# A change to a kernel

A Trainium2 kernel in raw Bass. Each change is traced through the code before it is run; then its result is given, and at the end why.

## The inputs

From the reference program:

~~~python
D_MODEL = 1024
BATCH = 1
SEQ = 512
DEPTH = 2
N_MIXERS = 2
N_A_LAYERS = (DEPTH + 1) // 2
N_B_LAYERS = DEPTH // 2
HEAD_DIM = 64
ATTN_SCALE = HEAD_DIM ** -0.5
A_DILATED = ((128, 1), (512, 4), (2048, 16))
A_N_GROUPS = 3
A_HEADS_PER_GROUP = D_MODEL // HEAD_DIM
A_HEADS = A_N_GROUPS * A_HEADS_PER_GROUP
A_GROUP_WIDTH = A_HEADS_PER_GROUP * HEAD_DIM
A_IN_COLS = A_N_GROUPS * 3 * A_GROUP_WIDTH
B_HEADS = D_MODEL // HEAD_DIM
B_WIDTH = B_HEADS * HEAD_DIM
B_IN_COLS = 3 * B_WIDTH + B_HEADS
Q_BLOCK = 128
REL_BUCKETS = 32
REL_MAX_DIST = 2048
N_GROUPS = 4
EXPERTS_PER_GROUP = 4
N_EXPERTS = N_GROUPS * EXPERTS_PER_GROUP
EXPERT_FF = D_MODEL // 4
TOP_K_IN_GROUP = 2
EPS = 1e-6
NEG_INF = -1e30
DEPTH_2 = 1
SSM_WIDTH = D_MODEL // 2
SSM_GROUP_SIZE = 16
SSM_GROUPS = SSM_WIDTH // SSM_GROUP_SIZE
SSM_STATE = 64
DT_MIN = 1e-3
DT_MAX = 1e-1
POOL_WIDTH = D_MODEL // 2
POOL_WINDOWS = (2, 4, 8, 16)
POOL_GROUPS = len(POOL_WINDOWS)
_drawn_inputs = setup_inputs
def setup_inputs(seed=0):
    out = dict(first_inputs(seed))
    for name, value in second_inputs(seed + 1).items():
        if name != "x":
            out[name + "_2"] = value
    return out
def setup_inputs(seed=0):
    import zlib
    import numpy as np
    out = dict(_drawn_inputs(seed))
    spreads = {}
    factors = {'norm_mix': 8.0,
     'norm_ffn': 4.099,
     'rel_bias': 4.679,
     'a_q_norm': 8.0,
     'a_k_norm': 8.0,
     'b_f_bias': 8.0,
     'b_q_norm': 8.0,
     'b_k_norm': 8.0,
     'router_group_b': 8.0,
     'router_expert_b': 8.0,
     'b_in_2': 40.01,
     'ssm_log_dt_2': 46.904,
     'ssm_lam_re_2': 64.0,
     'ssm_lam_im_2': 44.152,
     'ssm_b_re_2': 62.744,
     'ssm_b_im_2': 64.0,
     'ssm_c_re_2': 62.552,
     'ssm_c_im_2': 63.672,
     'ssm_b_glu_2': 64.0,
     'norm_g_2': 8.0,
     'ssm_d_2': 2.771,
     'ssm_w_glu_2': 7.877,
     'pool_scale_2': 8.0}
    for name, (base, spread) in spreads.items():
        noise = np.random.default_rng([zlib.crc32(name.encode()), seed]).standard_normal(out[name].shape)
        drawn = base * np.exp(spread * noise) if base else spread * noise
        out[name] = __import__('jax').numpy.asarray(drawn.astype(out[name].dtype))
    for name, factor in factors.items():
        out[name] = (out[name] * factor).astype(out[name].dtype)
    return out
~~~

## The kernel

This version passes the check below. Parts that the changes do not touch are left out, as marked.

~~~python
from contextlib import ExitStack
import numpy as np
import concourse.bass as bass
from concourse import mybir
F32 = mybir.dt.float32
F32R = mybir.dt.float32r
ALU = mybir.AluOpType
ACT = mybir.ActivationFunctionType
AX = mybir.AxisListType.X
P = 128
SEQ = 512
D = 1024
KT = D // P
TB = SEQ // P
HD = 64
HEADS = D // HD
PAIRS = HEADS // 2
GROUPS = 3
DILATION = (1, 4, 16)
N_EXP = 16
# ... lines 21 to 28 left out
DIAG = (384, 256, 64)
DIAG_AT = (0, 384, 640)
# ... lines 31 to 33 left out
SP_ = 64
ST = SG * SP_ // P
CH = 8
# ... lines 37 to 51 left out
    order = [("w_ada0", n) for n in range(16)]
# ... lines 53 to 60 left out
    def moe(layer):
        def expert(e):
            return [(f"w_{x}{layer}", 2 * e + n) for n in range(2) for x in ("gate", "up")]
        found = []
        for e in range(N_EXP):
            found += expert(e)
            if e % EPG == 0 and e:
                found += [(f"w_down{layer}", KT * (e // EPG - 1) + n) for n in range(KT)]
        return found + [(f"w_down{layer}", KT * 3 + n) for n in range(KT)]
# ... lines 70 to 77 left out
class Lane:
    def __init__(self, sem):
        self.sem, self.count, self.steps, self.reached = sem, 0, [], {}
    def wait(self, marks):
        for mark in marks:
            if mark is None:
                continue
            sem, value = mark
            if self.reached.get(sem.name, 0) < value:
                self.reached[sem.name] = value
                self.steps.append((None, (sem, value), {}, None))
    def do(self, instruction, *args, after=(), signal=True, **kw):
        self.wait(after)
        if not signal:
            self.steps.append((instruction, args, kw, None))
            return None
        self.count += 1
        self.steps.append((instruction, args, kw, (self.sem, 1)))
        return (self.sem, self.count)
    def last(self):
        return (self.sem, self.count) if self.count else None
    def play(self, engine):
        for instruction, args, kw, inc in self.steps:
            if instruction is None:
                engine.wait_ge(args[0], args[1])
            elif inc is None:
                instruction(*args, **kw)
            else:
                instruction(*args, **kw).then_inc(*inc)
class Rotation:
    def __init__(self, tiles):
        self.tiles, self.users, self.n = tiles, [[] for _ in tiles], -1
    def take(self):
        self.n += 1
        i = self.n % len(self.tiles)
        users, self.users[i] = self.users[i], []
        return i, self.tiles[i], users
    def used(self, i, *marks):
        self.users[i] += marks
def build(nc, a, out):
    ctx = ExitStack()
    with ctx:
        def sb(name, shape, dt=F32):
            return ctx.enter_context(nc.sbuf_tensor(name, shape, dt))
        def sem(name):
            return ctx.enter_context(nc.semaphore(name))
        bank = [ctx.enter_context(nc.psum_tensor(f"bank{i}", [P, 512], F32)) for i in range(8)]
        pe, act, dve, pool = (Lane(sem(f"{n}_done")) for n in ("pe", "act", "dve", "pool"))
        sp = Lane(sem("sp_unused"))
        V, S, T, G = nc.vector, nc.scalar, nc.tensor, nc.gpsimd
        dma_count = {}
        def dma(lane, engine, dst, src, s, after=()):
            lane.wait(after)
            dma_count[s.name] = dma_count.get(s.name, 0) + 16
            lane.steps.append((engine.dma_start, (dst, src), {}, (s, 16)))
            return (s, dma_count[s.name])
        def everything():
            return [lane.last() for lane in (pe, act, dve, pool)]
        def phase():
            marks = everything()
            for lane in (pe, act, dve, pool):
                lane.wait(marks)
        mul, add, sub = ALU.mult, ALU.add, ALU.subtract
        x = sb("x", [P, KT, SEQ])
        h_high = sb("h_high", [P, KT, SEQ], F32R)
        h_low = sb("h_low", [P, KT, SEQ], F32R)
# ... lines 144 to 151 left out
        mod = sb("mod", [P, 2, 48])
# ... lines 153 to 184 left out
        s_cols, s_const, s_x, s_bias, s_scratch, s_out = (sem(n) for n in (
            "columns_loaded", "constants_loaded", "x_loaded", "bias_rows", "scratch_moved", "out_stored"))
        cols_in = dma(sp, nc.sync, cols[:, :], a["cols"], s_cols)
        for dst, src in ((ident, "ident"), (halves, "halves"), (ones, "ones")):
# ... lines 189 to 191 left out
        order = weight_order()
        loaded, splits = [], []
# ... lines 194 to 196 left out
        def load_next():
            assert len(loaded) < SLOTS or len(loaded) - SLOTS in consumed
            name, unit = order[len(loaded)]
            i, tile, users = slots.take()
            loaded.append((i, tile, dma(sp, nc.sync, tile, a[name][unit], slot_sem[i], users)))
        consumed = set()
        split_n = [0, 0]
        def split_next():
# ... lines 205 to 216 left out
            high, low = w_high[:, j, :], w_low[:, j, :]
            m = act.do(S.activation, high, tile, ACT.Copy, after=[arrived, *high_free[j]])
            m = dve.do(V.tensor_tensor, low, tile, high.bitcast(F32), sub, after=[m, *high_free[j]])
            high_free[j] = []
            slots.used(i, m)
            consumed.add(n)
            splits.append((j, high, low, m))
        used_n = [0]
        def next_unit(name, unit):
            n = used_n[0]
            assert order[n] == (name, unit), (order[n], name, unit)
            used_n[0] += 1
            return n
        def matmuls(steps, after):
            pe.wait(after)
            for n, (o, w, m, start, stop) in enumerate(steps):
                mark = pe.do(T.matmul, o, w, m, start=start, stop=stop, signal=n == len(steps) - 1)
            return mark
        def transposes(steps, after):
            pe.wait(after)
            for n, (o, i) in enumerate(steps):
# ... lines 238 to 248 stand in the diff
                self.low = low.rearrange("p (k n) -> p k n", n=P)
            def times(self, o, moving, after=(), cols=range(KT), first=True, last=True, final=True):
                pe.wait([self.ready, *after])
                steps = []
                for n, k in enumerate(cols):
                    high, low, mark = moving(n)
                    pe.wait([mark])
                    for q, (w, m) in enumerate(((self.low, high), (self.high, low), (self.high, high))):
                        start = first and n == 0 and q == 0
                        stop = last and n == len(cols) - 1 and q == 2
                        end = n == len(cols) - 1 and q == 2
                        done = pe.do(T.matmul, o, w[:, k, :], m, start=start, stop=stop, signal=end)
                if final:
                    high_free[self.j] = [done]
                return done
        def linear(name, unit, moving, o, after):
            return Unit(name, unit).times(o, moving, after)
        def halve(value, high, low, after, dst_free=(), engine=None):
            m = act.do(S.activation, high, value, ACT.Copy, after=[*after, *dst_free])
            lane, e = engine or (dve, V)
            return lane.do(e.tensor_tensor, low, value, high.bitcast(F32), sub, after=[m, *dst_free])
# ... lines 270 to 280 left out
        def ada_unit(layer, unit, banks, products=ada_prod, multiplier=(pool, G)):
# ... lines 282 to 296 left out
            si, part, su = ada_sum.take()
# ... lines 298 to 302 left out
        def ada_finish(keep=0):
            if len(ada_pending) <= keep:
                return None
            bi, b, users = ada_pending[0][2].take()
            todo, ada_pending[:] = ada_pending[:len(ada_pending) - keep], ada_pending[len(ada_pending) - keep:]
            for n, (layer, unit, banks, si, part, m) in enumerate(todo):
                done = matmuls([(b[:, n:n + 1], part[:, :], ones[:, 0:1], True, True)], [m, const_in, *users])
                ada_sum.used(si, done)
            for n, (layer, unit, banks, si, part, m) in enumerate(todo):
                mark = dve.do(V.tensor_tensor, mod[:, layer, unit:unit + 1], b[:, n:n + 1],
                              col("b_ada", 48 * layer + unit), add, after=[done])
            todo[0][2].used(bi, mark)
            return mark
# ... lines 316 to 322 left out
        class Norm:
            def __init__(self):
                self.waiting, self.n = None, 0
# ... lines 326 to 343 left out
            def apply(self, weight, shift, after, h_free=()):
                inverse = self.scale()
# ... lines 346 to 364 left out
        def modulated(layer, half, norm, sums, after):
            sc = mod[:, layer, 24 * half + 8:24 * half + 16]
            m = dve.do(V.scalar_tensor_tensor, scale_in[:, :], sc, 1.0, col(norm, 8 * layer, 8),
                       add, mul, after=after)
            return sums.apply(lambda k: scale_in[:, k:k + 1],
                              lambda k: mod[:, layer, 24 * half + k:24 * half + k + 1], [m, *after])
# ... lines 371 to 374 left out
        mixed = cut(8704, [PAIRS, SEQ])
        bias2 = Rotation([cut(12800 + 1024 * i, [2, SEQ]) for i in range(2)])
        O = cut(14848, [2, GROUPS, SEQ])
        m_rows = cut(17920, [GROUPS, SEQ])
        d_rows = cut(19456, [GROUPS, SEQ])
# ... lines 380 to 396 left out
            def __init__(self, layer, g, f, side, banks, h_in):
                self.layer, self.g, self.f, self.side = layer, g, f, side
                self.banks, self.h_in, self.ready, self.pending = banks, h_in, [], []
                self.unit = self.bank = None
# ... lines 401 to 422 left out
                def finish():
                    summed = matmuls([(bank[2][:, :], halves[:, :], tile[:, :], True, True)],
                                     [squared, *norm_free])
                    sq.used(i, summed)
                    e = inverse_root(HD, summed)
                    m = dve.do(V.scalar_tensor_tensor, buf[:, c, :], raw,
                               gain[:, 2 * layer + c:2 * layer + c + 1], rs[:, :], mul, mul,
                               after=[e, gain_ready, *qk_free[side]])
                    rs_free[:] = [m]
                    raws.used(ri, m)
                    self.ready.append(m)
# ... lines 434 to 436 left out
        out_free, o_free, rows_free, mixed_done = [], [[], []], [], []
        def attention(layer, g, f, side, proj):
# ... lines 439 to 473 left out
            def logits(c, hh):
# ... lines 475 to 485 left out
                for i, k0, w, at in places:
                    bias, marks = bias_of(hh, i, k0, w)
# ... lines 488 to 509 left out
            def turn(c, hh):
                pi, pt, places, powed = cells[c, hh]
                squares = [(i, k0 + s, at + s) for i, k0, w, at in places for s in range(0, w, P)]
                bi, b, users = tr_banks.take()
# ... lines 514 to 524 left out
            def values(c, hh):
# ... lines 526 to 535 left out
                if c == len(chunks) - 1 and hh == 1:
                    o = O[:, f % 2, g, :] if layer == 0 else mixed[:, f, :]
                    mark = dve.do(V.tensor_copy, grouped(o, g), straight(bank[7][:, :], g),
# ... lines 539 to 561 left out
            def widen_all():
                widened.extend(widen(src) for src in ((stat_m, stat_d) if layer == 0 else (stat_d,)))
            def rows():
                if layer == 0:
                    row_marks.append(spread(widened[0], m_rows[:, g, :]))
                    row_marks.append(spread(widened[1], d_rows[:, g, :]))
                    return
                i, b, done = spread(widened[0], None)
                vi, inverse, vu = vals.take()
                m = dve.do(V.reciprocal, inverse[:, :], b[:, :], after=[done, *vu])
                tr_banks.used(i, m)
                m = dve.do(V.tensor_tensor, mixed[:, f, :], mixed[:, f, :], inverse[:, :], mul,
                           after=[m, o_done[0]])
                vals.used(vi, m)
                mixed_done.append(m)
            def merge():
                if layer == 1 or g < GROUPS - 1:
                    return
# ... lines 580 to 612 stand in the diff
            for at in range(6):
                for c, step in ((at - gap - 1, values), (at - gap, turn), (at - 1, powers), (at, logits)):
                    if 0 <= c < n:
                        for hh in range(2):
                            if step is powers and gap == 1:
                                continue
                            stages[at].append(lambda c=c, hh=hh, step=step: step(c, hh))
                            if step is logits and gap == 1:
                                stages[at].append(lambda c=c, hh=hh: powers(c, hh))
            stages[1 if gap == 2 else 0].append(v_turn)
            stages[n + 1].insert(0, widen_all)
            stages[n + 2].append(rows)
            stages[n + 2].append(merge)
            return stages
        proj_banks = Rotation([bank[0], bank[1]])
        o_done, stats_done, row_marks, pair_bias, deferred = {}, [None], [], {}, []
        cq_ready, head_rows = [None], {}
        def attend(layer, todo, h_in, extra):
            ln_and_exp()
# ... lines 632 to 643 stand in the diff
                    if stages:
                        for step in stages.pop(0):
                            step()
                    for finish in proj.pending:
                        finish()
                    proj.pending = []
                    proj.half(c, 1)
                    extra(n, c)
                    if deferred:
                        deferred.pop(0)()
                    if stages:
                        for step in stages.pop(0):
                            step()
                assert not stages
# ... lines 658 to 700 stand in the diff
                return bass.AP(flat, at + 2 * f * 704, [[1, rows], [704, 2], [1, width]])
            ti, tile, after = bias2.take()
            dma(act, S, tile[:, :, 0:256], diagonals(DIAG_AT[0], P, 256), s_table, [stored, cleared, *after])
            m = dma(act, S, tile[:, :, 256:384], diagonals(DIAG_AT[1], P, P), s_table)
            for q in range(4):
                m = dma(act, S, tile[32 * q:32 * q + 32, :, 480 - 32 * q:512 - 32 * q],
# ... lines 707 to 733 stand in the diff
            first = cut(at + 180, [4])
            lg = cut(at + 192, [TB, 20])
            small = {n: cut(at + 272 + 16 * i, [TB, 4]) for i, n in enumerate(
                ("ge", "oh", "es", "oh1", "oh2", "tmp"))}
            one = {n: cut(at + 400 + 4 * i, [TB]) for i, n in enumerate(
                ("gmax", "gsum", "gw", "best", "m1", "m2", "w1", "w2"))}
            quad = cut(at + 448, [TB, 4, 4])
            gates = cut(at + 512, [TB, N_EXP])
            gate_t = cut(at + 576, [SEQ])[0:16, :]
            router_rows = cut(at + 1088, [SEQ])[0:20, :]
            silu = Rotation([cut(at + 1600 + 512 * i, [SEQ]) for i in range(6)])
# ... lines 745 to 827 stand in the diff
                spread_ = matmuls([(rb[:, :], ident[0:16, e:e + 1].broadcast_to([16, P]), gate_t,
                                    True, True)], [rows[0], *ru])
                for n, (si, st, m) in enumerate(parts):
                    m = dve.do(V.tensor_tensor, st, st, rb[:, :], mul, after=[spread_, m])
                    banks.used(ri, m)
                    high, low = (t[side][:, at + n, :] for t in (hid_high, hid_low))
                    m = halve(st, high, low, [m], hid_free[side], (pool, G))
                    silu.used(si, m)
                    hid_ready[side, at + n] = (high, low, m)
            def down(q):
                for n in range(KT):
                    i, b, users = banks.take()
                    done = linear(f"w_down{layer}", KT * q + n, lambda k: hid_ready[q % 2, k],
                                  b[:, :], users)
                    m = dve.do(V.scalar_tensor_tensor, x[:, n, :], b[:, :], mod[:, layer, 40 + n:41 + n],
                               x[:, n, :], mul, add, after=[done])
                    banks.used(i, m)
# ... lines 845 to 856 stand in the diff
        h_in = modulated(1, 0, "norm_mix", sums, [])
# ... lines 858 to 864 stand in the diff
            for k in range(KT):
                high, low, mark = h_in[k]
                pe.wait([mark])
                for part, (w, v) in enumerate(((f_low, high), (f_high, low), (f_high, high))):
                    done = pe.do(T.matmul, b[0:16, :], w[:, k, 0:16], v, start=k == 0 and part == 0,
                                 stop=k == KT - 1 and part == 2, signal=k == KT - 1 and part == 2)
            m = dve.do(V.tensor_scalar, z, b[0:16, :],
                       cols[0:16, COLS["f_bias"][0]:COLS["f_bias"][1]], None, add, after=[done])
            m2 = dve.do(V.scalar_tensor_tensor, lf, z, -1.0, z, mul, ALU.max, after=[m])
            e = act.do(S.activation, lf, lf, ACT.Exp, scale=-1.0, after=[m2])
            e = act.do(S.activation, lf, lf, ACT.Ln, bias=1.0, after=[e])
            m = dve.do(V.scalar_tensor_tensor, lf, z, 0.0, lf, ALU.min, sub, after=[e])
            m2 = dve.do(V.memset, one_row, 1.0)
            cum_done[0] = dve.do(V.tensor_tensor_scan, cum, one_row, lf, 0.0, mul, add, after=[m, m2])
            tr_banks.used(i, m)
        def turn_decay():
            i, b, users = tr_banks.take()
            done = transposes([(b[:, 16 * t:16 * t + 16], cum[:, P * t:P * t + P]) for t in range(TB)],
# ... lines 883 to 886 left out
        def decay_rows(e):
            i, b, users = tr_banks.take()
            done = matmuls([(b[:, :], ident[0:16, e:e + 1].broadcast_to([16, P]), cum, True, True)],
                           [cum_done[0], *users])
            head_rows[e] = act.do(S.activation, table[:, e, :], b[:, :], ACT.Copy, scale=-1.0,
                                  after=[done])
            tr_banks.used(i, head_rows[e])
        cum_done = [None]
        f_high, f_low = w_router_high, w_router_low
        m = act.do(S.activation, f_high[:, :, 0:16], f_w, ACT.Copy, after=[f_in])
        f_in = dve.do(V.tensor_tensor, f_low[:, :, 0:16], f_w, f_high[:, :, 0:16].bitcast(F32), sub,
                      after=[m])
        def more_decay(n, c):
            if n == 0 and c == 0:
                forget()
            if n == 0 and c == 1:
                turn_decay()
                for e in range(4):
                    decay_rows(e)
# ... lines 906 to 916 stand in the diff
            at[0] += int(np.prod(shape))
            return v
        ua, za, ub, zb = (take(4, SEQ) for _ in range(4))
        ga, gb = cut(8192, [8, SEQ]), cut(12288, [8, SEQ])
        ca_re, ca_im = take(ST, 9, SC), take(ST, 9, SC)
        toep = take(SG, P)
        bt = toep.rearrange("p (r s) n -> p r s n", r=2)
        bt_re, bt_im = bt[:, 0], bt[:, 1]
# ... lines 925 to 927 left out
        work = at[0]
        s_ssm = sem("ssm_loaded")
        bre_t, bim_t, cre_t, cim_t = (take(ST, SC) for _ in range(4))
        for dst, src in ((bre_t, "b_re"), (bim_t, "b_im"), (cre_t, "c_re"), (cim_t, "c_im")):
            ssm_in = dma(pool, G, dst, a[src], s_ssm)
        def c(fn, *args, after=(), **kw):
            return dve.do(fn, *args, after=[dve.last(), *after], **kw)
        m = act.do(S.activation, par["dt"], col("log_dt", 0, ST), ACT.Exp)
# ... lines 936 to 944 left out
        for name, turn_, shift in (("sin", 0.0, 0.0), ("cos", 0.25, np.pi / 2)):
# ... lines 946 to 954 left out
            dve.wait([m])
# ... lines 956 to 1001 left out
        for src, dst in ((ba_re, bt_re), (ba_im, bt_im)):
# ... lines 1003 to 1011 left out
        for q in range(SG // 4):
            for par_ in range(2):
                i, b, users = r.take()
                steps = []
                for j in range(2):
                    g = 4 * q + 2 * j + par_
                    s_, rows = g // 2, slice(SP_ * (g % 2), SP_ * (g % 2) + SP_)
# ... lines 1019 to 1029 left out
        stored = dma(pool, G, tap_dram, taps, s_taps, [taps_in])
        phase()
        pool.wait([stored])
        act.wait([stored])
        dve.wait([stored])
# ... lines 1035 to 1039 left out
        h_in = sums.apply(lambda k: col("norm_g", k), None, [])
        def project_in(n, dst, func, permuted=False, after=()):
# ... lines 1042 to 1054 left out
        stored = dma(pool, G, u_dram, ua.rearrange("p t (i c) -> p t i c", i=CH), s_u, ua_in)
# ... lines 1056 to 1083 left out
        for dst, turned, bks in ((w_re, bt_re, (0, 1, 3, 4)), (w_im, bt_im, (5, 6, 7, 2))):
# ... lines 1085 to 1094 left out
        banks2.users = [[w_done] for _ in banks2.users]
# ... lines 1096 to 1100 left out
        c(V.tensor_tensor, tw1, w_re, rot_re, mul, after=[w_done])
# ... lines 1102 to 1106 left out
        for s_ in range(ST):
# ... lines 1108 to 1138 left out
        stored = dma(pool, G, y_dram, y_sb, s_y, [y_out])
# ... lines 1140 to 1154 left out
        for gi, win in enumerate(POOL_WINDOWS):
            cur, span, flip = ub[:, gi, :], 1, 0
            while span < win:
                dst = (sums_a if flip == 0 else sums_b)[:, gi, :]
                m1 = c(V.tensor_tensor, dst[:, span:], cur[:, span:], cur[:, 0:SEQ - span], add,
# ... lines 1160 to 1167 left out
        dve.wait([y_in])
        act.wait([y_in])
# ... lines 1170 to 1184 left out
        for gi in range(4):
# ... lines 1186 to 1191 left out
            dve.wait([m])
# ... lines 1193 to 1196 left out
        for u in range(2):
            unit = Unit("w_glu", u)
# ... lines 1199 to 1215 left out
        yb_in = [(h_high[:, 4 + t, :], h_low[:, 4 + t, :],
                  halve(tc_[:, t, :], h_high[:, 4 + t, :], h_low[:, 4 + t, :], [yb_ready])) for t in range(4)]
        phase()
        merged = []
        for u in range(4):
            done_u = {}
            for name, src, gate in (("w_branch_a", ya_in, ga), ("w_branch_b", yb_in, gb)):
                unit = Unit(name, u)
                for j in range(2):
                    n = 2 * u + j
                    i, b, users = banks2.take()
                    done = unit.times(b[:, :], lambda k: src[k], users, range(4 * j, 4 * j + 4),
                                      final=j == 1)
                    m = dve.do(V.tensor_tensor, gate[:, n, :], gate[:, n, :], b[:, :], mul, after=[done])
                    banks2.used(i, m)
                    done_u[name, j] = m
            for j in range(2):
                n = 2 * u + j
                m = pool.do(G.tensor_tensor, ga[:, n, :], ga[:, n, :], gb[:, n, :], add,
# ... lines 1235 to 1241 stand in the diff
                       mul, mul, after=[inverse])
            stored = dma(act, S, out[:, k, :], x[:, k, :], s_out, [m])
        act.wait([stored, x_in])
        block = ctx.enter_context(nc.Block())
        @block.sync
        def _(engine):
            sp.play(engine)
        @block.tensor
# ... lines 1250 to 1260 left out
def bucket_rows():
    onehot = np.zeros((32, 704), np.float32)
    masked = np.zeros((16, 704), np.float32)
# ... lines 1264 to 1285 left out
def kernel(**inputs):
# ... lines 1287 to 1312 left out
    arr["first"] = np.tile(np.array([4, 3, 2, 1], np.float32), (P, 1))
# ... lines 1314 to 1318 left out
    for layer in range(2):
# ... lines 1320 to 1359 left out
~~~

## The check

Each version is built for the chip and then run in the instruction-level simulator with its race detector on. The run must end, and the outputs must be finite and agree with the reference within bounds. A version can fail by a data race, a semaphore race, a deadlock, NaN or inf, wrong values, a read of memory that it has not written, or a refusal by the build. The simulator fills memory that was never written with NaN and refuses most reads of bytes that still belong to an earlier tile. The race detector takes semaphore waits and drains, with what follows from them, as order. Queue order serves between TensorE's matmuls and transposes, except in the row-tile case below; on another engine it does not order a compute instruction's write after an earlier compute instruction's read, whatever the distance. It also counts as data races, when nothing orders them, two engines on one PSUM bank and 32-partition quadrant, reads included; two matmuls from different row tiles of one tiling mode into one bank and quadrant; and two Pool instructions in which different Q7 cores both read or both write the same 16 partitions, the cores being counted from each operand's start partition. A wait on an engine's compute instruction covers its earlier compute instructions. Most reads of SBUF or PSUM bytes last written under another tensor's name are refused, padding included.

## Change 1, to the kernel above

~~~diff
--- before.py
+++ after.py
@@ -238,11 +238,11 @@
                 mark = pe.do(T.transpose, o, i, ident[:i.shape[0], :i.shape[0]], signal=n == len(steps) - 1)
             return mark
         class Unit:
-            def __init__(self, name, unit):
+            def __init__(self, name, unit, ahead=2):
                 n = next_unit(name, unit)
                 while split_n[0] <= n:
                     split_next()
-                while sum(x is not None for x in splits[n + 1:]) < 2 and split_n[0] < len(order):
+                while sum(x is not None for x in splits[n + 1:]) < ahead and split_n[0] < len(order):
                     split_next()
                 self.j, high, low, self.ready = splits[n]
                 self.high = high.rearrange("p (k n) -> p k n", n=P)
@@ -580,33 +580,32 @@
                 marks, row_marks[:] = list(row_marks), []
                 top, part = merge_tmp[:, 0, :], merge_tmp[:, 1, :]
                 def step(*args, after=()):
-                    return pool.do(G.tensor_tensor, *args, after=[pool.last(), *after])
-                m = dve.do(V.tensor_tensor, top, m_rows[:, 0, :], m_rows[:, 1, :], ALU.max,
-                           after=[*marks, *rows_free])
-                m = dve.do(V.tensor_tensor, top, top, m_rows[:, 2, :], ALU.max, after=[m])
-                subs = [step(m_rows[:, j, :], m_rows[:, j, :], top, sub, after=[m])
-                        for j in range(GROUPS)]
-                def finish():
+                    return dve.do(V.tensor_tensor, *args, after=[dve.last(), *after])
+                step(top, m_rows[:, 0, :], m_rows[:, 1, :], ALU.max, after=[*marks, *rows_free])
+                step(top, top, m_rows[:, 2, :], ALU.max)
+                for j in range(GROUPS):
+                    m = step(m_rows[:, j, :], m_rows[:, j, :], top, sub)
+                def exponentials():
                     for j in range(GROUPS):
-                        e = act.do(S.activation, m_rows[:, j, :], m_rows[:, j, :], ACT.Exp,
-                                   after=[subs[j]])
+                        e = act.do(S.activation, m_rows[:, j, :], m_rows[:, j, :], ACT.Exp, after=[m])
+                    deferred.append(lambda: combine(e))
+                def combine(e):
+                    for j in range(GROUPS):
                         step(d_rows[:, j, :], d_rows[:, j, :], m_rows[:, j, :], mul, after=[e])
                         if j:
-                            total = step(d_rows[:, 0, :], d_rows[:, 0, :], d_rows[:, j, :], add)
+                            step(d_rows[:, 0, :], d_rows[:, 0, :], d_rows[:, j, :], add)
+                    dve.do(V.reciprocal, d_rows[:, 0, :], d_rows[:, 0, :], after=[dve.last()])
                     for j in range(GROUPS):
                         dst = top if j == 0 else part
                         step(dst, O[:, f % 2, j, :], m_rows[:, j, :], mul, after=[o_marks[j]])
                         if j:
                             step(top, top, part, add)
-                    deferred.append(lambda: last(total))
-                def last(total):
-                    inverse = dve.do(V.reciprocal, d_rows[:, 0, :], d_rows[:, 0, :], after=[total])
-                    m = step(mixed[:, f, :], top, d_rows[:, 0, :], mul, after=[inverse])
+                    m = step(mixed[:, f, :], top, d_rows[:, 0, :], mul)
                     rows_free[:] = [m]
                     o_free[f % 2] = [m]
                     mixed_done.append(m)
                 o_marks = dict(o_done)
-                deferred.append(finish)
+                deferred.append(exponentials)
             stages = [[] for _ in range(6)]
             n = len(chunks)
             gap = 1 if n == 3 else 2
@@ -632,12 +631,33 @@
             stages = []
             for n, (g, f) in enumerate([*todo, (None, None)]):
                 if g is None:
-                    for stage in stages:
+                    mixed_in = []
+                    ada_finish()
+                    def mixed_halves(pairs):
+                        for k in pairs:
+                            m = halve(mixed[:, k, :], h_high[:, k, :], h_low[:, k, :],
+                                      [mixed_done[k], projected])
+                            mixed_in.append((h_high[:, k, :], h_low[:, k, :], m))
+                    started = []
+                    def start_unit(n, part):
+                        if part == 0:
+                            started.append((Unit(f"w_out{layer}", n, 2 - n), *proj_banks.take()))
+                        unit, bi, b, users = started[n]
+                        cols_ = range(4) if part == 0 else range(4, KT - 1)
+                        unit.times(b[:, :], lambda k: mixed_in[cols_[k]], users, cols_, part == 0,
+                                   False, False)
+                    projected = pe.last()
+                    mixed_halves(range(PAIRS - 1))
+                    for n, stage in enumerate(stages):
                         for step in stage:
                             step()
+                        if n < 4:
+                            start_unit(n // 2, n % 2)
                     while deferred:
                         deferred.pop(0)()
-                    break
+                    mixed_halves([PAIRS - 1])
+                    mixed_done.clear()
+                    return lambda k: mixed_in[k], started
                 proj = Projector(layer, g, f, n % 2, proj_banks, h_in)
                 for c in range(3):
                     proj.half(c, 0)
@@ -658,43 +678,35 @@
                 for finish in proj.pending:
                     finish()
                 stages = attention(layer, g, f, n % 2, proj)
-        def project_out(name, x_gate, src, banks, after=()):
+        def project_out(name, x_gate, src, banks, started=()):
             sums = Norm()
             for n in range(KT):
-                i, b, users = banks.take()
-                done = linear(name, n, src, b[:, :], [*users, *after])
+                if n < len(started):
+                    unit, i, b, users = started[n]
+                    done = unit.times(b[:, :], lambda k: src(KT - 1), [], [KT - 1], first=False)
+                else:
+                    i, b, users = banks.take()
+                    done = linear(name, n, src, b[:, :], users)
                 if x_gate is None:
                     m = dve.do(V.tensor_tensor, x[:, n, :], x[:, n, :], b[:, :], add, after=[done])
                 else:
                     m = dve.do(V.scalar_tensor_tensor, x[:, n, :], b[:, :], x_gate(n), x[:, n, :], mul,
                                add, after=[done])
-                banks.used(i, m)
+                if n >= len(started):
+                    banks.used(i, m)
                 sums.feed(n, m)
             return sums
-        def mixed_halves():
-            turned = []
-            for f in range(PAIRS):
-                m = halve(mixed[:, f, :], h_high[:, f, :], h_low[:, f, :], [mixed_done[f], pe.last()])
-                turned.append((h_high[:, f, :], h_low[:, f, :], m))
-            mixed_done.clear()
-            return lambda k: turned[k]
         but2 = [bank[i] for i in (0, 1, 3, 4, 5, 6, 7)]
+        but01 = [bank[i] for i in (3, 4, 5, 6, 7)]
         onehot = cut(8704, [704])[0:32, :]
         masked = cut(8704 + 704, [704])[0:16, :]
         rel = cut(8704 + 1408, [48])[0:32, :]
         diag = cut(8704 + 1472, [704])[0:16, :]
         for dst, src in ((onehot, "onehot"), (masked, "masked"), (rel, "rel_bias")):
             bias_in = dma(pool, G, dst, a[src], s_bias)
-        for g in range(GROUPS):
-            w = slice(DIAG_AT[g], DIAG_AT[g] + DIAG[g])
-            done = matmuls([(bank[3 + g][0:16, 0:DIAG[g]], rel[:, 16 * g:16 * g + 16], onehot[:, w],
-                             True, True)], [bias_in])
-            diag_done = dve.do(V.tensor_tensor, diag[:, w], bank[3 + g][0:16, 0:DIAG[g]], masked[:, w],
-                               add, after=[done, bias_in])
         for tile in bias2.tiles:
             cleared = pool.do(G.memset, tile[:, :, 384:512], NEG)
         diag_dram = a["diag_scratch"]
-        stored = dma(pool, G, diag_dram, diag, s_bias, [diag_done])
         flat = diag_dram.tensor
         def load_bias(f):
             def diagonals(at, rows, width):
@@ -707,27 +719,33 @@
                         diagonals(DIAG_AT[2], 32, 32), s_table)
             pair_bias[f] = (ti, tile, m)
         s_table = sem("bias_tile_loaded")
-        load_bias(0)
         sums = Norm()
         for n in range(16):
             ada_unit(0, n, proj_banks, first_prod, (pool, G) if n % 3 == 0 else (dve, V))
             if n >= KT:
                 sums.feed(n - KT, x_in)
             mod_ready = ada_finish(0 if n == 15 else 1) or None
-        h_in = modulated(0, 0, "norm_mix", sums, [mod_ready, diag_done])
+        for g in range(GROUPS):
+            w = slice(DIAG_AT[g], DIAG_AT[g] + DIAG[g])
+            done = matmuls([(bank[3 + g][0:16, 0:DIAG[g]], rel[:, 16 * g:16 * g + 16], onehot[:, w],
+                             True, True)], [bias_in])
+            diag_done = dve.do(V.tensor_tensor, diag[:, w], bank[3 + g][0:16, 0:DIAG[g]], masked[:, w],
+                               add, after=[done, bias_in])
+        stored = dma(pool, G, diag_dram, diag, s_bias, [diag_done])
+        load_bias(0)
+        h_in = modulated(0, 0, "norm_mix", sums, [mod_ready])
         ada_left = [(0, n) for n in range(16, 48)] + [(1, n) for n in range(48)]
         def more_ada(n, c):
             ada_finish()
             for _ in range(min(ADA_AFTER[n % GROUPS][c], len(ada_left))):
                 ada_unit(*ada_left.pop(0), proj_banks)
-        attend(0, [(g, f) for f in range(PAIRS) for g in range(GROUPS)], h_in, more_ada)
-        mod_ready = ada_finish() or dve.last()
-        sums = project_out("w_out0", lambda n: mod[:, 0, 16 + n:17 + n], mixed_halves(),
-                           Rotation(but2), everything())
-        phase()
+        src, started = attend(0, [(g, f) for f in range(PAIRS) for g in range(GROUPS)], h_in, more_ada)
+        attended = everything()
+        sums = project_out("w_out0", lambda n: mod[:, 0, 16 + n:17 + n], src, Rotation(but01), started)
         w_router_high = sb("w_router_high", [P, KT, 20], F32R)
         w_router_low = sb("w_router_low", [P, KT, 20], F32R)
-        def moe(layer, sums):
+        moe_done = []
+        def moe(layer, sums, beside=()):
             at = 0
             router_w = cut(at, [KT, 20])
             router_b = cut(at + 160, [20])
@@ -745,83 +763,85 @@
             s_router = sem(f"router{layer}_loaded")
             for dst, src in ((router_w, a[f"w_router{layer}"]), (router_b, a[f"b_router{layer}"]),
                              (first, a["first"])):
-                router_in = dma(pool, G, dst, src, s_router)
+                router_in = dma(pool, G, dst, src, s_router, attended)
             h_in = modulated(layer, 1, "norm_ffn", sums, [router_in])
             rh = act.do(S.activation, w_router_high[:, :, :], router_w, ACT.Copy, after=[router_in])
             rl = dve.do(V.tensor_tensor, w_router_low[:, :, :], router_w,
                         w_router_high[:, :, :].bitcast(F32), sub, after=[rh])
-            pe.wait([rl])
-            for k in range(KT):
-                high, low, mark = h_in[k]
-                pe.wait([mark])
-                for q, (w, m) in enumerate(((w_router_low, high), (w_router_high, low),
-                                            (w_router_high, high))):
-                    done = pe.do(T.matmul, bank[3][0:20, :], w[:, k, :], m, start=k == 0 and q == 0,
-                                 stop=k == KT - 1 and q == 2, signal=k == KT - 1 and q == 2)
-            m = act.do(S.activation, router_rows, bank[3][0:20, :], ACT.Copy, after=[done])
-            routed = transposes([(bank[3][:, 20 * t:20 * t + 20], router_rows[:, P * t:P * t + P])
-                                 for t in range(TB)], [m])
+            def router_logits():
+                pe.wait([rl])
+                for k in range(KT):
+                    high, low, mark = h_in[k]
+                    pe.wait([mark])
+                    for q, (w, m) in enumerate(((w_router_low, high), (w_router_high, low),
+                                                (w_router_high, high))):
+                        done = pe.do(T.matmul, bank[3][0:20, :], w[:, k, :], m, start=k == 0 and q == 0,
+                                     stop=k == KT - 1 and q == 2, signal=k == KT - 1 and q == 2)
+                return act.do(S.activation, router_rows, bank[3][0:20, :], ACT.Copy, after=[done])
             def b3(v, n=4):
                 return v.unsqueeze(2).broadcast_to([P, TB, n])
             def d(fn, *args, after=(), **kw):
                 return dve.do(fn, *args, after=[dve.last(), *after], **kw)
-            d(V.tensor_tensor, lg, bank[3][:, 0:80].rearrange("p (t n) -> p t n", t=TB),
-              router_b.unsqueeze(1).broadcast_to([P, TB, 20]), add, after=[routed, router_in])
-            lgg, lge = lg[:, :, 0:4], lg[:, :, 4:20].rearrange("p t (g e) -> p t g e", g=4)
-            d(V.tensor_reduce, one["gmax"], lgg, AX, ALU.max)
-            m = d(V.tensor_tensor, small["tmp"], lgg, b3(one["gmax"]), sub)
-            e = act.do(S.activation, small["ge"], small["tmp"], ACT.Exp, after=[m])
-            d(V.tensor_reduce, one["gsum"], small["ge"], AX, add, after=[e])
-            d(V.reciprocal, one["gw"], one["gsum"])
-            def pick(dst, values, best):
-                d(V.tensor_reduce, best, values, AX, ALU.max)
-                d(V.tensor_tensor, small["tmp"], values, b3(best), ALU.is_equal)
-                d(V.tensor_tensor, small["tmp"], small["tmp"],
-                  first.unsqueeze(1).broadcast_to([P, TB, 4]), mul)
-                d(V.tensor_reduce, one["best"], small["tmp"], AX, ALU.max)
-                return d(V.tensor_tensor, dst, small["tmp"], b3(one["best"]), ALU.is_equal)
-            pick(small["oh"], small["ge"], one["gmax"])
-            d(V.tensor_tensor, quad, lge, small["oh"].unsqueeze(3).broadcast_to([P, TB, 4, 4]), mul)
-            d(V.tensor_reduce, small["es"], quad.rearrange("p t g e -> p t e g"), AX, add)
-            pick(small["oh1"], small["es"], one["m1"])
-            d(V.scalar_tensor_tensor, small["es"], small["oh1"], -3.0e38, small["es"], mul, add)
-            pick(small["oh2"], small["es"], one["m2"])
-            m = d(V.tensor_tensor, one["w2"], one["m2"], one["m1"], sub)
-            e = act.do(S.activation, one["w2"], one["w2"], ACT.Exp, after=[m])
-            d(V.tensor_scalar, one["w1"], one["w2"], 1.0, None, add, after=[e])
-            d(V.reciprocal, one["w1"], one["w1"])
-            d(V.tensor_tensor, one["w1"], one["w1"], one["gw"], mul)
-            d(V.tensor_tensor, one["w2"], one["w2"], one["w1"], mul)
-            d(V.tensor_tensor, small["oh1"], small["oh1"], b3(one["w1"]), mul)
-            d(V.tensor_tensor, small["oh2"], small["oh2"], b3(one["w2"]), mul)
-            d(V.tensor_tensor, small["oh1"], small["oh1"], small["oh2"], add)
-            m = d(V.tensor_tensor, gates.rearrange("p t (g e) -> p t g e", g=4),
-                  small["oh"].unsqueeze(3).broadcast_to([P, TB, 4, 4]),
-                  small["oh1"].unsqueeze(2).broadcast_to([P, TB, 4, 4]), mul)
-            gates_ready = m
+            def route(logits_in):
+                routed = transposes([(bank[3][:, 20 * t:20 * t + 20], router_rows[:, P * t:P * t + P])
+                                     for t in range(TB)], [logits_in])
+                d(V.tensor_tensor, lg, bank[3][:, 0:80].rearrange("p (t n) -> p t n", t=TB),
+                  router_b.unsqueeze(1).broadcast_to([P, TB, 20]), add, after=[routed, router_in])
+                lgg, lge = lg[:, :, 0:4], lg[:, :, 4:20].rearrange("p t (g e) -> p t g e", g=4)
+                d(V.tensor_reduce, one["gmax"], lgg, AX, ALU.max)
+                m = d(V.tensor_tensor, small["tmp"], lgg, b3(one["gmax"]), sub)
+                e = act.do(S.activation, small["ge"], small["tmp"], ACT.Exp, after=[m])
+                d(V.tensor_reduce, one["gsum"], small["ge"], AX, add, after=[e])
+                d(V.reciprocal, one["gw"], one["gsum"])
+                def pick(dst, values, best):
+                    d(V.tensor_reduce, best, values, AX, ALU.max)
+                    d(V.tensor_tensor, small["tmp"], values, b3(best), ALU.is_equal)
+                    d(V.tensor_tensor, small["tmp"], small["tmp"],
+                      first.unsqueeze(1).broadcast_to([P, TB, 4]), mul)
+                    d(V.tensor_reduce, one["best"], small["tmp"], AX, ALU.max)
+                    return d(V.tensor_tensor, dst, small["tmp"], b3(one["best"]), ALU.is_equal)
+                pick(small["oh"], small["ge"], one["gmax"])
+                d(V.tensor_tensor, quad, lge, small["oh"].unsqueeze(3).broadcast_to([P, TB, 4, 4]), mul)
+                d(V.tensor_reduce, small["es"], quad.rearrange("p t g e -> p t e g"), AX, add)
+                pick(small["oh1"], small["es"], one["m1"])
+                d(V.scalar_tensor_tensor, small["es"], small["oh1"], -3.0e38, small["es"], mul, add)
+                pick(small["oh2"], small["es"], one["m2"])
+                m = d(V.tensor_tensor, one["w2"], one["m2"], one["m1"], sub)
+                e = act.do(S.activation, one["w2"], one["w2"], ACT.Exp, after=[m])
+                d(V.tensor_scalar, one["w1"], one["w2"], 1.0, None, add, after=[e])
+                d(V.reciprocal, one["w1"], one["w1"])
+                d(V.tensor_tensor, one["w1"], one["w1"], one["gw"], mul)
+                d(V.tensor_tensor, one["w2"], one["w2"], one["w1"], mul)
+                d(V.tensor_tensor, small["oh1"], small["oh1"], b3(one["w1"]), mul)
+                d(V.tensor_tensor, small["oh2"], small["oh2"], b3(one["w2"]), mul)
+                d(V.tensor_tensor, small["oh1"], small["oh1"], small["oh2"], add)
+                m = d(V.tensor_tensor, gates.rearrange("p t (g e) -> p t g e", g=4),
+                      small["oh"].unsqueeze(3).broadcast_to([P, TB, 4, 4]),
+                      small["oh1"].unsqueeze(2).broadcast_to([P, TB, 4, 4]), mul)
+                return m
+            gates_ready = [None]
             banks = Rotation([bank[i] for i in (0, 1, 4, 5, 6, 7)])
             rows = [None]
             def gate_rows():
                 done = transposes([(bank[3][0:16, P * t:P * t + P], gates[:, t, :]) for t in range(TB)],
-                                  [gates_ready])
+                                  [gates_ready[0]])
                 rows[0] = act.do(S.activation, gate_t, bank[3][0:16, :], ACT.Copy, after=[done])
             hid_ready = {}
             hid_free = [[], []]
             sums = Norm()
-            def expert(e):
+            def products(e, n):
+                gi, gb, gu = banks.take()
+                g_done = linear(f"w_gate{layer}", 2 * e + n, lambda k: h_in[k], gb[:, :], gu)
+                si, st, su = silu.take()
+                s_ = act.do(S.activation, st, gb[:, :], ACT.Silu, after=[g_done, *su])
+                banks.used(gi, s_)
+                ui, ub, uu = banks.take()
+                u_done = linear(f"w_up{layer}", 2 * e + n, lambda k: h_in[k], ub[:, :], uu)
+                m = dve.do(V.tensor_tensor, st, ub[:, :], st, mul, after=[u_done, s_])
+                banks.used(ui, m)
+                return si, st, m
+            def gated(e, parts):
                 side, at = e // EPG % 2, 2 * (e % EPG)
-                parts = []
-                for n in range(2):
-                    gi, gb, gu = banks.take()
-                    g_done = linear(f"w_gate{layer}", 2 * e + n, lambda k: h_in[k], gb[:, :], gu)
-                    si, st, su = silu.take()
-                    s_ = act.do(S.activation, st, gb[:, :], ACT.Silu, after=[g_done, *su])
-                    banks.used(gi, s_)
-                    ui, ub, uu = banks.take()
-                    u_done = linear(f"w_up{layer}", 2 * e + n, lambda k: h_in[k], ub[:, :], uu)
-                    m = dve.do(V.tensor_tensor, st, ub[:, :], st, mul, after=[u_done, s_])
-                    banks.used(ui, m)
-                    parts.append((si, st, m))
                 if e == 0:
                     gate_rows()
                 ri, rb, ru = banks.take()
@@ -845,12 +865,25 @@
                     if q == 3:
                         sums.feed(n, m)
                 hid_free[q % 2] = [done]
+            parts = {}
             for e in range(N_EXP):
-                expert(e)
+                first_ = products(e, 0)
+                if e == 0:
+                    logits_in = router_logits()
+                if e > 1:
+                    gated(e - 1, parts.pop(e - 1))
+                parts[e] = [first_, products(e, 1)]
+                if e == 0:
+                    gates_ready[0] = route(logits_in)
+                if e == 1:
+                    gated(0, parts.pop(0))
                 if e % EPG == 0 and e:
                     down(e // EPG - 1)
+                for work in beside:
+                    work(e)
+            gated(N_EXP - 1, parts.pop(N_EXP - 1))
             down(3)
-            phase()
+            moe_done[:] = everything()
             return sums
         sums = moe(0, sums)
         s_f = sem("forget_loaded")
@@ -858,7 +891,7 @@
         f_w, z, lf, cum = (mixed[:, 7, 0:128].rearrange("p (k n) -> p k n", n=HEADS),
                            mixed[0:16, 6, :], mixed[0:16, 5, :], mixed[0:16, 4, :])
         one_row = mixed[0:16, 3, :]
-        f_in = dma(pool, G, f_w, a["w_f"], s_f)
+        f_in = dma(pool, G, f_w, a["w_f"], s_f, moe_done)
         def forget():
             i, b, users = tr_banks.take()
             pe.wait([f_in, *users])
@@ -906,11 +939,11 @@
             if n == 0 and c == 2 or n == 1 and c < 2:
                 for e in range(4):
                     decay_rows(4 + 4 * (c == 0) * (n == 1) + 8 * (c == 1) * (n == 1) + e)
-        attend(1, [(0, f) for f in range(PAIRS)], h_in, more_decay)
-        sums = project_out("w_out1", lambda n: mod[:, 1, 16 + n:17 + n], mixed_halves(),
-                           Rotation(but2), everything())
+        src, started = attend(1, [(0, f) for f in range(PAIRS)], h_in, more_decay)
+        attended = everything()
+        sums = project_out("w_out1", lambda n: mod[:, 1, 16 + n:17 + n], src, Rotation(but01), started)
+        sums = moe(1, sums)
         phase()
-        sums = moe(1, sums)
         at = [0]
         def take(*shape):
             v = cut(at[0], list(shape))
@@ -1235,7 +1268,7 @@
                             after=[done_u["w_branch_a", j], done_u["w_branch_b", j]])
                 m = halve(ga[:, n, :], merged_high[:, n, :], merged_low[:, n, :], [m])
                 merged.append((merged_high[:, n, :], merged_low[:, n, :], m))
-        sums = project_out("w_out2", None, lambda k: merged[k], Rotation(but2), [act.last(), dve.last()])
+        sums = project_out("w_out2", None, lambda k: merged[k], Rotation(but2))
         inverse = sums.scale()
         for k in range(KT):
             m = dve.do(V.scalar_tensor_tensor, x[:, k, :], x[:, k, :], col("final_g", k), rs[:, :],
~~~

### Trace

1. Hunks in order.
   - `Unit` gains `ahead`, default 2.
   - `merge` moves its Pool arithmetic to DVE, split into `exponentials` and `combine` (`m_rows`, `d_rows`, `O`, `mixed`).
   - The last trip of `attend` halves seven pairs into `h_high`/`h_low` and starts two `w_out` units in `proj_banks` (banks 0 and 1).
   - `project_out` finishes those units with k=7, takes banks 3 to 7 for the rest, and loses `after`.
   - The diag matmuls, `stored` and `load_bias(0)` move after the 16 ada units.
   - In `moe`, the phases around it go, the router loads wait for `attended`, and `gated(e-1)` lags `products(e, ...)`.
   - `f_in` waits for `moe_done`. `phase()` follows the second `moe`. The third `project_out` loses its two marks.

2. Do the weight units still match `order`? `w_out` units 0 and 1 are requested while the last stages run, and the printed stage steps request none. `products(e,0)` asks gate 2e, up 2e, and `products(e,1)` asks gate 2e+1, up 2e+1. At e=4, `down(0)` follows both. That is the printed `moe` order.

3. Does `ahead` overwrite a held weight? Unit 0 leaves units 1 and 2 split. Unit 1 is created with ahead 1, which unit 2 already meets, so no fourth split happens while unit 0 is unfinished. The final `times` calls set `high_free` for units 0 and 1 before `Unit("w_out", 2)` asks for units 3 and 4. The held set is three units, which is the ordinary size of current plus two.

4. Do the partial products add up? Part 0 has `cols_` 0..3 with start at k=0. Part 1 has 4..6 and no start. The last call has `[7]`, `first=False`, and `src(KT - 1)`. The weight index k and the `mixed_in` index agree in each. The Trainium skill's PSUM page says a matmul without `first_mm` accumulates where the bit is set. No other group opens in banks 0 and 1 after the top `ada_finish()`, whose bank is registered through `used` and waited through `users`.

5. Does `mixed_done[6]` exist at the early halves? In layer 0, the stages of (2,6) run during (0,7), `merge` coming by stage 5. Then (0,7) pops `exponentials` at c=2 and (1,7) pops `combine` at c=0. In layer 1, `rows` of f=6 runs during f=7. Entries 0..6 exist. Pair 7 is appended by the last stages or by `while deferred`.

6. Does halving overwrite an `h_in` still being read? The halves wait for `projected = pe.last()`, taken after the last projection. The remaining attention stages read Q, K, V and tables.

7. Is the DVE merge ordered? Each `step` waits for `dve.last()`. The first also waits for `marks` and `rows_free`. `Exp` waits for the third subtraction. The first `d_rows` product waits for the last `Exp`, covering the earlier two. The reciprocal waits for the preceding DVE step, and the next product waits for the reciprocal. `O` is read after `o_marks[j]`. No stale read remains.

8. Are banks 3 to 7 free for `project_out` units 2 onward? PE first runs unit 0 with k=7, waiting for the halve mark of pair 7. That DVE mark follows all DVE attention reads and waits for an ACT instruction behind all ACT attention reads. Pool cannot read PSUM. The fresh empty `users` are therefore harmless here. The same mark covers the earlier `mod` writes.

9. Start-up: `bias_in` is waited by the diag matmuls, and `stored` waits for `diag_done`. ACT waits for `stored` before its table loads, and nothing behind that ACT wait is needed by `diag_done`. Banks 3 to 5 are read by DVE before the modulated marks, which PE waits for, so attention is ordered after them. The ada product placement is left out.

10. `moe`: the router loads wait for all four engines' attention work. `modulated` waits for `router_in`, and every product waits for `h_in`, so arena reuse follows. `logits_in` is ACT's read of bank 3 and `routed` waits for it. `route` reads bank 3 through `lg`, and `gate_rows` waits for `gates_ready[0]`. Silu use 2e reuses tile 2e-6, whose expert e-3 was gated. `gated(3)` precedes `down(0)`, `gated(7)` precedes `down(1)`, and `gated(15)` precedes `down(3)`. Expert 8 writes side 0 at e=9 behind `hid_free[0]`.

11. After `moe(0)`, ACT waits for `f_in`, issued behind `moe_done`, and DVE waits for that ACT mark. PE reaches projection through `h_in`, which needs the norm of all eight x tiles and hence the last `down` reads. Stale `proj_banks` users do no harm. Norm scratch beside the earlier router loads is in left-out lines.

12. Third `project_out`: `Rotation(but2)` starts with bank 0 and empty `users`. Its first matmul waits only for the unit's `ready` and `merged[0]`. With ahead 2, `w_out2` unit 0 was split at creation of `w_branch_a` unit 3, so `ready` covers DVE reads through u=2. Could bank 0 be among the final four takes, whose DVE reads come later? The removed `dve.last()` covered them. The printed loop makes 16 takes, but the starting index and tile list of `banks2` are left out. Bank 1 onward is safe, since PE has waited for `merged[7]` by then. Only bank 0 depends on the hidden phase.

13. The restructured attention tail and `moe` close on transitive marks. The riskiest access is the first `w_out2` matmul into bank 0. It is safe if the rotation ends with bank 0 outside the last four takes, and otherwise it is a PSUM data race. The printed lines establish no certain fault, so the forecast leans towards a pass, with that race as the main alternative.

Verdict before the run: it passes the check (chance of passing: 60 in 100).

### Result

The version passed the check.

## Why change 1 passed

A near version read memory that it had not written, or went out of bounds:

~~~text
RuntimeError: Attempt to read data for sbuf tensor mod (id: 16) accessed memory that's uninitialized
~~~

From that version to this one:

~~~diff
--- before.py
+++ after.py
@@ -633,4 +633,5 @@
                 if g is None:
                     mixed_in = []
+                    ada_finish()
                     def mixed_halves(pairs):
                         for k in pairs:
~~~

The easiest place to break is the end of the first `attend`. `more_ada` calls `ada_finish()` and only then issues new `ada_unit` calls, so any units issued by its final call are still pending when the projections end. Only `ada_finish` writes `mod[:, layer, unit:unit + 1]`, with a DVE add. The change drops `mod_ready = ada_finish() or dve.last()` after `attend`. In its place stands `ada_finish()` in the `if g is None:` branch, before the `w_out` units take banks 0 and 1.

The near version differs by that one line and stopped on a read of `mod` that was uninitialized. With the line missing, no printed call after layer 0's attention empties `ada_pending`, and `more_decay` never does. The columns left over are likely the last ones of `ada_left`, in layer 1. The message names no column, and `ADA_AFTER` is left out. The deciding rule is the check's refusal of unwritten reads, confirmed by the message.

The call also comes before `proj_banks.take()`. Its bank's DVE reader is therefore registered by `todo[0][2].used(bi, mark)` and returned as `users`, which the started unit waits for before writing that bank.

On a chip. No chip run of this version is shown, and a pass in the simulator leaves that open.

The trace in hindsight. The forecast was right. Steps 4 and 8 came nearest to the deciding place. Step 4 uses the top `ada_finish()` only for bank reuse, and step 8 says the halve mark covers "the earlier `mod` writes". Neither asks whether every `mod` column gets a write, and step 1 lists neither the removed nor the added call. Step 12 rested on the left-out start and tiles of `banks2`. The pass settles its bank 0 doubt for the simulator only. Steps 9 and 11 left the ada products' placement and the norm scratch open, and the pass settles both to the same extent.

To carry over. When a change removes or moves the call that flushes a pending list, find which entries are still queued at the last trip and which remaining call writes their results before the first read. Then check that the new place still registers the flush's bank reader before that bank is taken again.
